# A change to a kernel

A Trainium2 kernel in Tile. Each change is traced through the code before it is run; then its result is given, and at the end why.

## The inputs

From the reference program:

~~~python
D_MODEL = 1024
BATCH = 1
SEQ = 2048
DEPTH = 1
DEC_BATCH = 8
DEC_SEQ = 16
PAST_LEN = 512
CHUNK = 64
M_HEADS = 4
M_HEAD_DIM = 128
M_WIDTH = M_HEADS * M_HEAD_DIM
A_Q_HEADS = 8
A_KV_HEADS = 2
A_HEAD_DIM = 64
A_GROUP = A_Q_HEADS // A_KV_HEADS
A_WIDTH = A_Q_HEADS * A_HEAD_DIM
KV_WIDTH = A_KV_HEADS * A_HEAD_DIM
MIX_WIDTH = M_WIDTH + A_WIDTH
IN_WIDTH = 4 * M_WIDTH + 2 * M_HEADS + A_WIDTH + 2 * KV_WIDTH
WINDOW = 128
WIN_CHUNKS = WINDOW // CHUNK
ROPE_THETA = 10000.0
D_FF = 2816
UP_WIDTH = 2 * D_FF
CONV_W = 3
LN_EPS = 1e-5
DEEPNORM_ALPHA = (2 * DEPTH) ** 0.25
DEEPNORM_BETA = (8 * DEPTH) ** -0.25
kernel_name = 'hybrid_mlstm_swa_convffn_stream_step'
_drawn_inputs = setup_inputs
def setup_inputs(seed: int = 0) -> dict:
    key = jax.random.key(seed)
    ks = jax.random.split(key, 24)
    def nrm(k, shape, scale):
        return jax.random.normal(k, shape, jnp.float32) * scale
    return {
        'x_prompt': nrm(ks[0], (BATCH, SEQ, D_MODEL), 1.0),
        'x_sample': nrm(ks[1], (DEC_BATCH, DEC_SEQ, D_MODEL), 1.0),
        'state_mlstm_C': nrm(ks[2], (DEPTH, DEC_BATCH, M_HEADS, M_HEAD_DIM, M_HEAD_DIM), 0.3),
        'state_mlstm_n': nrm(ks[3], (DEPTH, DEC_BATCH, M_HEADS, M_HEAD_DIM), 0.3),
        'state_mlstm_m': nrm(ks[4], (DEPTH, DEC_BATCH, M_HEADS), 1.0),
        'cache_swa_k': nrm(ks[5], (DEPTH, DEC_BATCH, WINDOW, A_KV_HEADS, A_HEAD_DIM), 1.0),
        'cache_swa_v': nrm(ks[6], (DEPTH, DEC_BATCH, WINDOW, A_KV_HEADS, A_HEAD_DIM), 1.0),
        'state_conv': nrm(ks[7], (DEPTH, DEC_BATCH, CONV_W - 1, UP_WIDTH), 1.0),
        'w_in': nrm(ks[8], (DEPTH, D_MODEL, IN_WIDTH), D_MODEL ** -0.5),
        'b_igate': nrm(ks[9], (DEPTH, M_HEADS), 0.1),
        'b_fgate': jnp.linspace(3.0, 6.0, M_HEADS, dtype=jnp.float32)[None, :] + nrm(ks[10], (DEPTH, M_HEADS), 0.1),
        'g_mlstm_norm': 1.0 + nrm(ks[11], (DEPTH, M_WIDTH), 0.02),
        'attn_sinks': nrm(ks[12], (DEPTH, A_Q_HEADS), 0.5),
        'w_out': nrm(ks[13], (DEPTH, MIX_WIDTH, D_MODEL), MIX_WIDTH ** -0.5 * DEEPNORM_BETA),
        'ln1_g': 1.0 + nrm(ks[14], (DEPTH, D_MODEL), 0.02),
        'ln1_b': nrm(ks[15], (DEPTH, D_MODEL), 0.02),
        'w_up': nrm(ks[16], (DEPTH, D_MODEL, UP_WIDTH), D_MODEL ** -0.5),
        'w_conv': nrm(ks[17], (DEPTH, CONV_W, UP_WIDTH), CONV_W ** -0.5),
        'b_conv': nrm(ks[18], (DEPTH, UP_WIDTH), 0.02),
        'w_down': nrm(ks[19], (DEPTH, D_FF, D_MODEL), D_FF ** -0.5 * DEEPNORM_BETA),
        'ln2_g': 1.0 + nrm(ks[20], (DEPTH, D_MODEL), 0.02),
        'ln2_b': nrm(ks[21], (DEPTH, D_MODEL), 0.02),
    }
def setup_inputs(seed=0):
    import zlib
    import numpy as np
    out = dict(_drawn_inputs(seed))
    spreads = {}
    factors = {'g_mlstm_norm': 21.665,
     'attn_sinks': 200.0,
     'ln1_g': 2.758,
     'ln1_b': 2.75,
     'b_conv': 6.948,
     'ln2_g': 25.864,
     'ln2_b': 24.016,
     'cache_swa_k': 6.852,
     'cache_swa_v': 5.457}
    for name, (base, spread) in spreads.items():
        noise = np.random.default_rng([zlib.crc32(name.encode()), seed]).standard_normal(out[name].shape)
        drawn = base * np.exp(spread * noise) if base else spread * noise
        out[name] = __import__('jax').numpy.asarray(drawn.astype(out[name].dtype))
    for name, factor in factors.items():
        out[name] = (out[name] * factor).astype(out[name].dtype)
    return out
~~~

## The kernel

This version passes the check below. Parts that the changes do not touch are left out, as marked.

~~~python
from contextlib import ExitStack, nullcontext
import numpy as np
import concourse.bass as bass
import concourse.tile as tile
from concourse import mybir
F32 = mybir.dt.float32
F32R = mybir.dt.float32r
AF = mybir.ActivationFunctionType
ALU = mybir.AluOpType
AX = mybir.AxisListType
P = 128
D = 1024
KD = D // P
SEQ = 2048
DB = 8
DS = 16
NPT = SEQ // P
NT = NPT + 1
TOK = NT * P
MH = 4
FF = 2816
NFF = FF // P
NUP = 2 * NFF
EPS = 1e-5
ALPHA = 2.0 ** 0.25
KSCALE = float(np.float32(128.0 ** -0.5))
NEG = -1e30
RING = 3
NBANKS = 5
HOLDS = {"pm": 6500, "pgr": 4000, "pnum": 5000, "ppo": 6500}
WB = 4
IBLOCKS = [[0, 1, 2, 3, 16], [4, 5, 6, 7], [8, 9, 10, 11], [12, 13, 14, 15]]
OBLOCKS = [[16, 0, 1], [2, 3, 4, 5], [6, 7, 8, 9], [10, 11, 12, 13], [14, 15]]
NG = 5
# ... lines 35 to 41 stand in the diff
DORDER = (1, 2, 4, 6, 5, 3, 7)
DLAST = (1, 2, 4, 6, 5, 7, 3)
DUNITS = [range(k, min(k + 2, NK2)) for k in range(0, NK2, 2)]
def _consts():
    c = {}
    c["ident"] = np.eye(P, dtype=np.float32)
    l = np.arange(P)
    c["mcau"] = np.where(l[:, None] <= l[None, :], 0.0, NEG).astype(np.float32)
    c["mblk"] = np.where((l[:, None] <= l[None, :]) & (l[:, None] // DS == l[None, :] // DS), 0.0, NEG).astype(np.float32)
    ch = l[:, None] // 64
    kc = l[None, :] // 64
    own = np.where(kc <= ch, 0.0, NEG)
    prev = np.where(kc >= ch, 0.0, NEG)
    c["mswa"] = np.concatenate([own, prev, own], 1).astype(np.float32)
    half = 32
    inv = (np.float32(10000.0) ** (-np.arange(half, dtype=np.float32) / np.float32(half))).astype(np.float32)
    pos = np.concatenate([np.arange(SEQ), 512 + np.tile(np.arange(DS), DB)]).astype(np.float32)
    ang = (pos[:, None] * inv[None, :]).astype(np.float32)
    rp = np.stack([np.cos(ang), -np.sin(ang), np.sin(ang)], 1).astype(np.float32)
    c["rope"] = rp.reshape(NT, P, 3, half).transpose(1, 0, 2, 3)
    sel = np.zeros((36, MH), np.float32)
    for h in range(MH):
        sel[h, h] = sel[32 + h, h] = -1.0
    c["sel"] = sel
    segs = np.ones((MH, P), np.float32)
    segs[:, ::DS] = 0.0
    rst = np.zeros((MH, P), np.float32)
    rst[:, ::DS] = -3e38
    c["seg"] = np.stack([np.zeros((MH, P), np.float32), segs, rst], 1)
    return c
def _layout(i):
    f = lambda n: np.asarray(i[n], dtype=np.float32)
    a = dict(_consts())
    x = np.concatenate([f("x_prompt")[0], f("x_sample").reshape(P, D)], 0)
    a["x"] = x.reshape(NT, P, D)
    a["xq"] = x[:SEQ].reshape(4, 2, HT, 2, 4, P).transpose(0, 3, 1, 5, 4, 2)
    a["xs"] = x[SEQ:].reshape(P, KD, P).transpose(2, 1, 0)
    w = f("w_in")[0]
    qa = w[:, 2056:2568].reshape(D, 2, 4, 64).transpose(0, 2, 1, 3).reshape(D, 512)
    qk = [np.concatenate([w[:, c:c + HT], w[:, 512 + c:512 + c + HT]], 1) for c in (0, HT)]
    wi = np.stack([*qk, qa, w[:, 1536:2048], w[:, 1024:1536]], 0)
    a["wi"] = wi.reshape(NG, 2, 4, P, 2, HT).transpose(0, 4, 1, 3, 2, 5)
    w4 = np.concatenate([w[:, 2052:2056], w[:, 2048:2052], w[:, 2568:2824]], 1)
    a["wg"] = w4.reshape(4, 2, P, 264).transpose(0, 2, 1, 3)
    wo = f("w_out")[0]
    wa = wo[512:].reshape(2, 4, 64, D).transpose(1, 0, 2, 3).reshape(512, D)
    wo = np.concatenate([wo[:512], wa], 0)
    a["wo"] = wo.reshape(4, 2, P, 2, 512).transpose(3, 0, 2, 1, 4)
    a["wup"] = f("w_up")[0].reshape(KD, P, NUP, P).transpose(2, 1, 0, 3)
    a["wdn"] = f("w_down")[0].reshape(NFF, P, D)
    a["cw"] = np.concatenate([f("w_conv")[0].reshape(3, NUP, P), f("b_conv")[0].reshape(1, NUP, P)], 0).transpose(2, 1, 0)
    a["sconv"] = f("state_conv")[0].reshape(DB, 2, NUP, P).transpose(3, 2, 0, 1)
    a["kcT"] = f("cache_swa_k")[0].reshape(DB, P, P).transpose(2, 0, 1)
    a["vc"] = f("cache_swa_v")[0].reshape(DB, P, P).transpose(1, 0, 2)
    c0 = f("state_mlstm_C")[0].transpose(2, 1, 0, 3)
    n0 = f("state_mlstm_n")[0].transpose(2, 1, 0)[..., None]
    a["cn0"] = np.concatenate([c0, n0], -1)
    a["m0"] = f("state_mlstm_m")[0].T
    gb = np.concatenate([f("b_fgate")[0], f("b_igate")[0]])
    a["gb"] = np.broadcast_to(gb, (P, 8))
    a["gm"] = f("g_mlstm_norm").reshape(MH, P).T
    sk = f("attn_sinks")[0].reshape(2, 4)
    a["sink"] = np.broadcast_to(sk.reshape(8), (P, 8))
    a["sinkx"] = np.repeat(sk.reshape(8), DS).reshape(P, 1)
    for n in ("ln1_g", "ln1_b", "ln2_g", "ln2_b"):
        a[n] = f(n)
    return {n: np.ascontiguousarray(v, dtype=np.float32) for n, v in a.items()}
OUTS = {
    "y": (NT, P, D),
    "cn_p": (P, MH, 129), "m_p": (MH, 1), "kv_p": (P, 256), "conv_p": (P, NUP, 2),
    "cn_s": (P, MH, DB, 129), "m_s": (MH, DB), "kv_s": (P, 256), "conv_s": (P, NUP, DB, 2),
}
def _results(r):
    C = np.ascontiguousarray
    y = r["y"].reshape(TOK, D)
    cp, cs = r["cn_p"], r["cn_s"]
    return (
        C(y[:SEQ].reshape(1, SEQ, D)), C(y[SEQ:].reshape(DB, DS, D)),
        C(cp[:, :, :128].transpose(1, 0, 2)[None, None]), C(cp[:, :, 128].T[None, None]),
        C(r["m_p"].reshape(1, 1, MH)),
        C(r["kv_p"][:, :128].reshape(1, 1, P, 2, 64)), C(r["kv_p"][:, 128:].reshape(1, 1, P, 2, 64)),
        C(r["conv_p"].transpose(2, 1, 0).reshape(1, 1, 2, 2 * FF)),
        C(cs[:, :, :, :128].transpose(2, 1, 0, 3)[None]), C(cs[:, :, :, 128].transpose(2, 1, 0)[None]),
        C(r["m_s"].T[None]),
        C(r["kv_s"][:, :128].reshape(1, DB, DS, 2, 64)), C(r["kv_s"][:, 128:].reshape(1, DB, DS, 2, 64)),
        C(r["conv_s"].transpose(2, 3, 1, 0).reshape(1, DB, 2, 2 * FF)),
# ... lines 128 to 162 left out
class Prog:
    def __init__(self, tc, a):
        self.tc, self.nc, self.a = tc, tc.nc, a
    def pool(self, name, bufs=1, space=None, **kw):
# ... lines 167 to 169 left out
    def split(self, hi, lo, src):
        nc = self.nc
        nc.scalar.copy(hi, src)
# ... lines 173 to 178 left out
    def run(self):
        PS = bass.MemoryType.PSUM
        nb = len(OBLOCKS)
        with ExitStack() as es:
# ... lines 183 to 206 left out
            for b in range(nb - 1):
# ... lines 208 to 215 left out
            dense = self.o_block(nb - 1)
# ... lines 217 to 234 left out
            self.f2, f2cm = enter("f2sb")
            self.f3, f3cm = enter("f3sb")
# ... lines 237 to 239 left out
            self.f2, f2cm = enter("dsb")
# ... lines 241 to 243 left out
    def setup(self):
# ... lines 245 to 258 left out
        self.zw = [dp.tile([4, P, 1024], F32, name=f"zw{j}") for j in range(NFF)]
        self.zc = [dp.tile([P, 2, len(FBLOCKS[0]) * P], F32, name=f"zc{j}") for j in range(NFF)]
        self.zM = [dp.tile([1, MH, P + 1], F32, name=f"zM{i}") for i in range(2)]
        self.zt = dp.tile([2, NK2, P, D], F32, name="zt")
        self.zf = [dp.tile([NFF, P, len(b) * P], F32, name=f"zf{i}") for i, b in enumerate(FBLOCKS)]
# ... lines 264 to 273 left out
    def i_begin(self):
        self.ib = [self.dps.tile([P, 512], F32, name="dps", tag="dps") for _ in range(3)]
        it = []
        nb = len(IBLOCKS)
        for b in range(nb):
# ... lines 279 to 283 left out
            for g in range(NG):
# ... lines 285 to 290 left out
                elif g + 1 < NG:
# ... lines 292 to 296 left out
            if b + 1 < nb:
# ... lines 298 to 300 left out
        for i in it:
            if i[0] == "p":
                uq.append(i)
            elif ("g", i[3], 0) not in uq:
# ... lines 305 to 308 left out
        self.us = self.ur = 0
# ... lines 310 to 319 left out
    def half(self, shape):
        n = self.halves[0]
        self.halves[0] += 1
        if self.extra is not None:
            e = (n - self.extra) % (2 * WB + 2)
            if e < 2:
                return self.wx.tile(shape, F32R, name="w", tag="wex", bufs=2)
        self.turn = 1 - self.turn
        return self.wp.tile(shape, F32R, name="w", tag=("wlo", "whi")[self.turn], bufs=WB)
# ... lines 329 to 343 left out
    def next_raw(self):
# ... lines 345 to 352 left out
        if u[0] == "p":
# ... lines 354 to 368 left out
            elif self.kept(u):
# ... lines 370 to 374 left out
        elif u[0] == "g":
# ... lines 376 to 381 left out
    def next_split(self):
        V = self.nc.vector
        if self.us >= self.ur:
            return False
        u = self.uq[self.us]
# ... lines 387 to 389 left out
        self.us += 1
        if u[0] == "g":
            e = self.raw_of.pop(u)
            w = self.half([P, 2, 2, 264])
# ... lines 394 to 397 left out
        hi, lo = self.half([P, 1024]), self.half([P, 1024])
# ... lines 399 to 401 left out
        elif u[0] == "p" and u[1] == 0:
# ... lines 403 to 410 left out
    def split_first(self, g, s, hi, lo):
        nc, V = self.nc, self.nc.vector
# ... lines 413 to 421 left out
        elif s == 6:
# ... lines 423 to 439 left out
        elif s in (3, 5, 4):
# ... lines 441 to 449 left out
    def x_steps(self, b, *steps):
        nc, V = self.nc, self.nc.vector
        r = lambda q: self.xr[b, q]
        for s in steps:
# ... lines 454 to 457 left out
            elif s == "t2":
                V.tensor_add(self.xt[0], self.xt[0], r(1))
            elif s == "t4":
                V.tensor_sub(r(4), r(3), self.xt[0])
                self.xt[1] = True
            elif s == "t1":
                V.tensor_sub(r(2), r(2), r(1))
            else:
# ... lines 466 to 468 left out
                for i in range(n):
                    k = slice(i * 4 // n, (i + 1) * 4 // n)
                    nc.scalar.copy(h[:, k], x[:, k])
                    V.tensor_sub(l[:, k], x[:, k], h[:, k].bitcast(F32))
    def x_single(self, *steps):
        nc, V = self.nc, self.nc.vector
        raw = self.single_raw
        for i in steps:
# ... lines 477 to 480 left out
            nc.scalar.copy(t[:, 0], src)
# ... lines 482 to 488 left out
    def i_dense(self):
        nc, a = self.nc, self.a
        nb = len(IBLOCKS)
# ... lines 492 to 520 left out
        after = None
        for item in self.items:
# ... lines 523 to 530 left out
            if item[0] == "t":
# ... lines 532 to 539 left out
                if ti == 1:
                    if b + 1 < nb:
# ... lines 542 to 545 left out
                elif ti == 3 and b or ti == 4:
# ... lines 547 to 565 left out
            if g == last and b + 1 < nb:
# ... lines 567 to 574 left out
            if g == last and b + 1 == nb and s in (7, 5, 2, 3):
# ... lines 576 to 578 left out
            if b >= nb // 2 and g < last:
# ... lines 580 to 584 left out
        self.logs_of(nb - 1)
# ... lines 586 to 624 left out
    def i_keys(self, b, ti, ps):
# ... lines 626 to 628 left out
        nc.scalar.copy(kv, ps[:, 8:264])
        nc.scalar.copy(self.gates[b][:, ti, :], ps[:, :8])
# ... lines 631 to 642 left out
    def i_out(self, b, g, i, j, src):
        nc = self.nc
        ev = src if i else self.zev()
        if g == 3:
            nc.scalar.activation(ev, src, AF.Tanh, scale=0.5)
            nc.vector.tensor_scalar_add(ev, ev, 1.0)
        elif not i:
            nc.scalar.copy(ev, src)
# ... lines 651 to 653 left out
    def i_after(self, b, g, s):
        nc, V = self.nc, self.nc.vector
        A, B, C = self.ib
        copy = lambda d, x: nc.scalar.activation(d, x, AF.Copy, scale=KSCALE) if g < 2 else nc.scalar.copy(d, x)
        def add(u):
            if g < 2:
                V.scalar_tensor_tensor(u, C, KSCALE, u, op0=ALU.mult, op1=ALU.add)
            else:
                V.tensor_add(u, C, u)
        if s == 1 and g == 0:
            return nc.scalar.copy(B, A).ins
        elif s == 6:
            self.u2 = self.zev()
            copy(self.u2, B)
        elif s == 2:
            self.i_out(b, g, 0, 0, A)
        elif s == 5:
            u4 = self.zev()
            copy(u4, B)
            add(u4)
            self.i_out(b, g, 1, 1, u4)
        elif s == 4:
            add(self.u2)
            self.i_out(b, g, 1, 0, self.u2)
            if b == 0:
                self.i_batch(g)
        elif s == 3:
            self.i_out(b, g, 0, 1, B)
            if g + 1 < NG:
                nc.scalar.copy(B, A)
    def i_batch(self, g):
# ... lines 685 to 688 left out
        if g == 2:
            nc.scalar.copy(ev, ps)
# ... lines 691 to 693 left out
        if g < 2:
            nc.scalar.copy(ev[:, :HT], ps[:, :HT])
            nc.scalar.activation(ev[:, HT:], ps[:, HT:], AF.Copy, scale=KSCALE)
            self.trans = g, ev
            return
        if g == 3:
            nc.scalar.activation(ev, ps, AF.Tanh, scale=0.5)
            nc.vector.tensor_scalar_add(ev, ev, 1.0)
        else:
            nc.scalar.copy(ev, ps)
        nc.sync.dma_start((self.zog, self.zv)[g - 3][t], ev)
    def i_transposes(self):
# ... lines 706 to 712 left out
        nc.scalar.copy(out, ps.rearrange("p a b -> p (a b)"))
# ... lines 714 to 718 left out
        nc, V = self.nc, self.nc.vector
# ... lines 720 to 734 left out
    def rope(self, A, t, nt):
        V = self.nc.vector
        n = A.shape[-1]
        B = self.mp.tile([P, 512], F32, name="rb", tag="rb", bufs=1)[:, :n]
        r, i0 = self.angles[t]
        cos, ms, sin = [r[:, i0:i0 + nt, i:i + 1, :] for i in range(3)]
        w = A.rearrange("p (t x d) -> p t x d", t=nt, d=32)
        h = lambda z, s: z.rearrange("p (t h s d) -> p t h s d", t=nt, s=2, d=32)[:, :, :, s]
        over = lambda z: z.to_broadcast([P, nt, n // (64 * nt), 32])
        V.tensor_mul(h(B, 0), h(A, 1), over(ms))
        V.tensor_mul(h(B, 1), h(A, 0), over(sin))
        V.tensor_mul(w, w, cos.to_broadcast([P, nt, n // (32 * nt), 32]))
        V.tensor_add(A, A, B)
# ... lines 748 to 754 left out
    def x_pair(self, b, p):
        nc, nb = self.nc, len(OBLOCKS)
# ... lines 757 to 765 left out
        nc.scalar.copy(h, raw)
# ... lines 767 to 794 left out
    def t_setup(self):
# ... lines 796 to 823 left out
        self.C = self.work("C", [P, MH, 129], bufs=2)
        nc.vector.memset(self.C, 0.0)
# ... lines 826 to 832 left out
    def gate_logs(self, b):
# ... lines 834 to 841 left out
        V = nc.vector
        V.scalar_tensor_tensor(e, x, -1.0, x, op0=ALU.mult, op1=ALU.min)
# ... lines 844 to 849 left out
        for c in (15.0, 13.0, 11.0, 9.0, 7.0, 5.0, 3.0):
            V.scalar_tensor_tensor(p, p, 1.0 / c, s2, op0=ALU.add, op1=ALU.mult)
        V.scalar_tensor_tensor(p, p, 1.0, s, op0=ALU.add, op1=ALU.mult)
        V.tensor_scalar_min(x, x, 0.0)
        V.scalar_tensor_tensor(x, p, -2.0, x, op0=ALU.mult, op1=ALU.add)
# ... lines 855 to 866 left out
    def y_row(self, i, b, M):
        self.nc.vector.scalar_tensor_tensor(self.ay[i][32:36], b, -1.0, M, op0=ALU.mult, op1=ALU.subtract)
# ... lines 869 to 886 left out
    def m_chain(self):
# ... lines 888 to 911 left out
        nc.sync.dma_start(self.a["cn_p"], self.C)
    def m_rows(self, t, b, ti):
        V = self.nc.vector
# ... lines 915 to 917 left out
        V.tensor_tensor_scan(bc, lf, self.seg[:, 0], 0.0, op0=ALU.add, op1=ALU.add)
        V.tensor_sub(a_, li, bc)
        V.tensor_tensor_scan(M, self.seg[:, 0], a_, self.mc, op0=ALU.add, op1=ALU.max)
# ... lines 921 to 951 left out
    def m_exps(self, dt, col):
        for h in range(MH):
            self.nc.scalar.activation(dt[:, h], dt[:, h], AF.Exp, bias=col[:, h:h + 1])
    def m_inter(self, wi):
        for h in range(MH):
            self.nc.scalar.activation(wi[:, h, :P], wi[:, h, :P], AF.Exp, bias=wi[:, h, P:], scale=-1.0)
# ... lines 958 to 971 left out
    def m_norm(self, num, emt, og):
        nc = self.nc
        V = nc.vector
# ... lines 975 to 984 left out
        for h in range(MH):
            V.scalar_tensor_tensor(hn[:, h], num[h // 2][:, h % 2, :P], mv[:, h, 0:1], og[:, h], op0=ALU.subtract, op1=ALU.mult)
# ... lines 987 to 993 left out
    def m_scaled(self, hn):
        hn, s, r = hn
        self.nc.vector.tensor_mul(s, s, r)
        for h in range(MH):
            self.nc.scalar.activation(hn[:, h], hn[:, h], AF.Copy, scale=s[:, h:h + 1])
# ... lines 999 to 1001 left out
    def m_out(self, t, hn):
# ... lines 1003 to 1007 left out
        for h in range(MH):
            nc.scalar.activation(mix[:, h], ps[:, h], AF.Copy, scale=self.gm[:, h:h + 1])
        self.mix_out(t, 0, mix)
    def m_tile(self, t, load):
        nc = self.nc
        V = nc.vector
# ... lines 1014 to 1033 left out
        for j in range(2):
            ps = self.bank([P, 2, 129], "pnum")
            for i in range(2):
                h = 2 * j + i
                nc.tensor.matmul(ps[:, i], sd[:, h], v1[:, h], start=True, stop=False)
                nc.tensor.matmul(ps[:, i], qk[:, h], self.C[:, h], start=False, stop=True)
            num.append(ps)
        Cn = self.work("C", [P, MH, 129], bufs=2)
        for j in range(2):
# ... lines 1043 to 1046 left out
            for i in range(2):
                h = 2 * j + i
                V.scalar_tensor_tensor(Cn[:, h], self.C[:, h], wi[:, h, P - 1:P], ps[:, i], op0=ALU.mult, op1=ALU.add)
        self.C = Cn
# ... lines 1051 to 1091 left out
    def swa(self, t):
        nc = self.nc
        V = nc.vector
# ... lines 1095 to 1110 left out
        def scores(j0):
# ... lines 1112 to 1120 left out
            for kvh in range(2):
                for j in range(2):
                    c = 2 * kvh + j
                    V.tensor_tensor_reduce(out=sc[:, c, :N], in0=ps[kvh][:, j, :nk].rearrange("p a b -> p (a b)"), in1=mask, scale=1.0, scalar=-3e38,
                                           op0=ALU.add, op1=ALU.max, accum_out=mx[:, c:c + 1])
            w = lambda x: x.rearrange("p (k j) -> p k j", k=2)
            V.scalar_tensor_tensor(w(mx), w(mx), -0.125, sink[1], op0=ALU.mult, op1=ALU.min)
            V.tensor_add(w(es), sink[0], w(mx))
            return sc, mx, es, sm
        def exps(sc, mx, es, sm):
            nc.scalar.activation(es, es, AF.Exp)
            for j in range(4):
                nc.scalar.activation(sc[:, j, :N], sc[:, j, :N], AF.Exp, bias=mx[:, j:j + 1], scale=0.125, accum_out=sm[:, j:j + 1])
        def divided(sc, mx, es, sm):
            V.tensor_add(sm, sm, es)
            V.reciprocal(sm, sm)
            for j in range(4):
                nc.scalar.activation(sc[:, j, :N], sc[:, j, :N], AF.Copy, scale=sm[:, j:j + 1])
# ... lines 1139 to 1152 left out
        for kt in range(nk + 1):
            new = self.work("pth", [P, 2, 512], bufs=2) if kt < nk else None
            for kvh in range(2) if kt < nk else ():
# ... lines 1156 to 1158 left out
                nc.scalar.copy(new[:, kvh], pp)
# ... lines 1160 to 1169 left out
        nc.scalar.copy(mix.rearrange("p a b -> p (a b)"), po)
        self.mix_out(t, 4, mix)
    def t_sample(self):
        nc, a = self.nc, self.a
        V = nc.vector
# ... lines 1175 to 1185 left out
        V.tensor_tensor_scan(bc, self.seg[:, 1], lf, 0.0, op0=ALU.mult, op1=ALU.add)
        V.tensor_sub(a_, li, bc)
        V.tensor_copy(ar, a_)
        V.tensor_max(ar[:, ::DS], ar[:, ::DS], self.m0)
        V.tensor_tensor_scan(M, self.seg[:, 2], ar, 0.0, op0=ALU.add, op1=ALU.max)
        ms = self.one("r_ms", [MH, DB])
        V.tensor_add(ms, bc[:, DS - 1::DS], M[:, DS - 1::DS])
        nc.sync.dma_start(a["m_s"], ms)
        b3 = lambda r: r.rearrange("p (b l) -> p b l", b=DB)
        V.tensor_sub(b3(x), b3(M), self.m0.rearrange("p (b o) -> p b o", o=1).to_broadcast([MH, DB, DS]))
# ... lines 1196 to 1215 left out
        def state(h):
            cn = self.work("qk" if h == 2 else "pth", [P, DB, 129], bufs=2, name="cns")
# ... lines 1218 to 1220 left out
        qm = [self.work("sc", [P, DB * P], bufs=2, name="qm") for i in range(2)]
# ... lines 1222 to 1225 left out
        last = lambda w, h, b0, n: w[:, h, DS - 1::DS].rearrange("p (b o) -> p b o", o=1)[:, b0:b0 + n].to_broadcast([P, n, 129])
        def weighted(h):
            vws = []
            for tag, b0 in zip((("qh", "ql", "qa"), ("mixa", "v1", "hn"))[h % 2], (0, 3, 6)):
                nb = min(3, DB - b0)
                vw = self.work(tag, [P, nb, 129], bufs=2 if tag == "v1" else 1, name="vws")
                V.tensor_mul(vw, v1[:, h:h + 1, :].to_broadcast([P, nb, 129]), last(dt, h, b0, nb))
                vws.append((vw, b0, nb))
            return vws
        vws = weighted(0)
        for j in range(2):
            ps = self.bank([P, 2, 129], "pnum")
            for i in range(2):
# ... lines 1239 to 1243 left out
                dg = bass.AP(q.tensor, q.offset, [list(q.ap[0]), [P + DS, DB], [1, DS]])
                V.tensor_copy(dg, b3(qw[:, h]))
                nc.tensor.matmul(ps[:, i], sd[:, h], v1[:, h], start=True, stop=False)
                for bb in range(DB):
                    nc.tensor.matmul(ps[:, i], q[:, bb * P:(bb + 1) * P], cn[:, bb], start=False, stop=bb == DB - 1)
                nc.gpsimd.tensor_mul(cn, cn, last(wi, h, 0, DB))
                for vw, b0, nb in vws:
                    pc = self.bank([P, 3, 129], "pcs")
                    nc.tensor.matmul(pc[:, :nb].rearrange("p b e -> p (b e)"), ktok[:, h], vw.rearrange("p b e -> p (b e)"), start=True, stop=True)
                    V.tensor_add(cn[:, b0:b0 + nb], cn[:, b0:b0 + nb], pc[:, :nb])
# ... lines 1254 to 1266 left out
    def swa_cache(self, half):
        nc, a = self.nc, self.a
        HB = DB // 2
        bs = slice(half * HB, half * HB + HB)
# ... lines 1271 to 1275 left out
    def swa_sample(self, load, kvc):
        nc, a = self.nc, self.a
        V = nc.vector
# ... lines 1279 to 1281 left out
        qs = self.work("qh", [P, DB, 64], name="qs")
        V.tensor_copy(qs.rearrange("p b (j l) -> p j b l", j=4), pq.rearrange("p j (b l) -> p j b l", b=DB))
# ... lines 1284 to 1287 left out
        NK = P + DS
        HB = DB // 2
        sk = self.sinkx.to_broadcast([P, HB])
        for half in range(2):
            bs = slice(half * HB, half * HB + HB)
            kc, vc = kvc
            vn = self.work("pth", [DS, HB, P], bufs=2, name="vn")
            nc.sync.dma_start(vn, self.zkv[t][half * 64:half * 64 + 64, P:].rearrange("(b l) e -> l b e", b=HB))
            sc = self.work("sc", [P, HB, NK], bufs=2, name="scs")
            mx, es, sm = [self.work(n, [P, HB], bufs=2) for n in ("amx", "aes", "asm")]
            for b0 in (0, 2):
                ps = self.bank([P, 2, NK], "pscs")
                for i in range(2):
                    b = half * HB + b0 + i
                    for kvh in range(2):
                        rs = slice(64 * kvh, 64 * kvh + 64)
                        nc.tensor.matmul(ps[rs, i, :P], qs[rs, b], kc[rs, b0 + i], start=True, stop=True)
                        nc.tensor.matmul(ps[rs, i, P:], qs[rs, b], ks[rs, b * DS:(b + 1) * DS], start=True, stop=True)
                V.tensor_reduce(mx[:, b0:b0 + 2], ps, axis=AX.X, op=ALU.max)
                V.tensor_copy(sc[:, b0:b0 + 2], ps)
            V.scalar_tensor_tensor(mx, mx, 0.125, sk, op0=ALU.mult, op1=ALU.max)
# ... lines 1309 to 1311 left out
            for b in range(HB):
                nc.scalar.activation(sc[:, b], sc[:, b], AF.Exp, bias=mx[:, b:b + 1], scale=0.125, accum_out=sm[:, b:b + 1])
# ... lines 1314 to 1319 left out
            pp2 = self.bank([DS, HB, P], "ppt2")
# ... lines 1321 to 1323 left out
            nc.scalar.copy(pts[:, 0], pp)
            nc.scalar.copy(pts[:DS, 1], pp2)
            yield 860, 2500
            for kvh in range(2):
                po = self.bank([64, HB, 64], "ppo")
                cs = slice(64 * kvh, 64 * kvh + 64)
                for b in range(HB):
                    nc.tensor.matmul(po[:, b], vc[:, b, cs], pts[:, 0, b, cs], start=True, stop=False)
                    nc.tensor.matmul(po[:, b], vn[:, b, cs], pts[:DS, 1, b, cs], start=False, stop=True)
                (V.tensor_copy if kvh else nc.scalar.copy)(
                    mix[cs].rearrange("p j (b l) -> p j b l", b=DB)[:, :, bs], po.rearrange("p b (j l) -> p j b l", j=4))
            if half == 0:
                kvc = self.swa_cache(1)
            yield 1900, 500 if half else 7000
        self.mix_out(t, 4, mix)
    def norm_last(self, y, g, bb, dst, st):
        nc, V = self.nc, self.nc.vector
        mv, s = self.stats(y, st)
        for c in (slice(0, 512), slice(512, 1024)):
            V.scalar_tensor_tensor(y[:, c], y[:, c], mv[:, 0:1], g[:, c], op0=ALU.subtract, op1=ALU.mult)
        for c in (slice(0, 512), slice(512, 1024)):
            V.scalar_tensor_tensor(y[:, c], y[:, c], s[:, 0:1], bb[:, c], op0=ALU.mult, op1=ALU.add)
            nc.sync.dma_start(dst[:, c], y[:, c])
    def stats(self, y, st=None):
        nc = self.nc
        V = nc.vector
        half = st is not None
        if not half:
# ... lines 1352 to 1354 left out
        for i in range(half, 2):
# ... lines 1356 to 1360 left out
    def norm(self, y, g, bb, z):
        V = self.nc.vector
# ... lines 1363 to 1365 left out
        mv, s = self.stats(y, st)
        yield
        V.scalar_tensor_tensor(y, y, mv[:, 0:1], g, op0=ALU.subtract, op1=ALU.mult)
        yield
        V.scalar_tensor_tensor(y, y, s[:, 0:1], bb, op0=ALU.mult, op1=ALU.add)
        self.nc.sync.dma_start(z, y)
    def o_setup(self):
        self.ln1, self.norms, self.ynext = [], [], []
        for n in ("ln1_g", "ln1_b"):
            t = self.mp.tile([P, D], F32, name="o_" + n, tag="o_" + n)
            self.nc.sync.dma_start(t, self.a[n].to_broadcast([P, D]))
            self.ln1.append(t)
    def o_x(self, t):
        y = self.xp.tile([P, D], F32, name="ymix", tag=("oh1", "ol1", "oh2", "ol2")[self.ny % 4], bufs=1)
        self.ny += 1
        self.nc.sync.dma_start(y, self.a["x"][t])
        return y
    def o_block(self, b):
        nc, nb = self.nc, len(OBLOCKS)
        tiles = OBLOCKS[b]
        ys = self.ynext + [self.o_x(t) for t in tiles[len(self.ynext):]]
        self.ynext = []
        outs = [self.fp.tile([P, D], F32, name="ymix", tag="hst", bufs=2) for _ in tiles] if b == nb - 1 else ys
        for hf in range(2):
            c = slice(hf * 512, hf * 512 + 512)
            steps = 0
            for cost, ti, ps in self.group(b, tiles, 8 * b + 4 * hf, hf == 1):
                yield cost
                if ps is None:
                    steps += 1
                    if hf and b + 1 < nb and steps == 8 * len(tiles) - 6:
                        self.ynext = [self.o_x(t) for t in OBLOCKS[b + 1][:2]]
                    if steps % 2 == 0 and self.norms and next(self.norms[0], self) is self:
                        del self.norms[0]
                    if hf == 0 and b and self.sums < NK2 and steps in (2, 14, 20):
                        self.d_sums(self.sums, (2, 14, 20).index(steps))
                        self.sums += steps == 20
                    continue
                y = outs[ti]
                nc.vector.scalar_tensor_tensor(y[:, c], ys[ti][:, c], ALPHA, ps, op0=ALU.mult, op1=ALU.add)
                if hf and b < nb - 1:
                    self.norms.append(self.norm(y, *self.ln1, self.zh[tiles[ti]]))
        assert b < nb - 1 or self.sums == NK2
        self.late = list(zip(outs, tiles))
    def late_done(self, dense):
        for i, cost in enumerate(dense):
            if i == 12:
                self.i_done = len(IBLOCKS)
            yield cost
    def o_late(self):
        nc, V = self.nc, self.nc.vector
        st = []
        for y, t in self.late:
            st.append(self.stats(y))
            yield
        for hf in range(2):
            c = slice(hf * 512, hf * 512 + 512)
            gb = self.f3.tile([P, 2, 512], F32, name="lnp", tag="th", bufs=1)
            for i, n in enumerate(("ln1_g", "ln1_b")):
                nc.sync.dma_start(gb[:, i], self.a[n][:, c].to_broadcast([P, 512]))
            yield
            yield
            for (y, t), (mv, s) in zip(self.late, st):
                V.scalar_tensor_tensor(y[:, c], y[:, c], mv[:, 0:1], gb[:, 0], op0=ALU.subtract, op1=ALU.mult)
                V.scalar_tensor_tensor(y[:, c], y[:, c], s[:, 0:1], gb[:, 1], op0=ALU.mult, op1=ALU.add)
                if hf:
                    nc.sync.dma_start(self.zh[t], y)
                yield
    def f_setup(self):
        nc, a, fp = self.nc, self.a, self.fp
        one = lambda n, sh, dt=F32: fp.tile(sh, dt, name=n, tag=n, bufs=1)
        self.cw = one("cw", [P, NUP, 4])
        nc.sync.dma_start(self.cw, a["cw"])
        nc.vector.tensor_scalar_mul(self.cw[:, :NFF], self.cw[:, :NFF], 0.5)
# ... lines 1440 to 1451 stand in the diff
        tiles = FBLOCKS[b]
        hs = {}
        tags = ["hst", "hst"] if b else ["hh1", "hl1", "hh7", "hl7", "hh6", "hl6"]
        def load(ti):
            if ti < len(tiles):
                tag = tags[ti] if ti < len(tags) else "hst"
                hs[ti] = fp.tile([P, D], F32, name="hst", tag=tag, bufs=2 if tag == "hst" else 1)
                (nc.sync if b else nc.scalar).dma_start(hs[ti], self.zh[tiles[ti]])
        for ti in range(len(tags)):
            load(ti)
        yield
        for ti in range(len(tiles)):
            for i in range(2):
                ps = self.fup.tile([P, 4, P], F32, name="fht", tag="fht", bufs=2)
                for k in range(4):
                    nc.tensor.transpose(ps[:, k], hs[ti][:, (4 * i + k) * P:(4 * i + k + 1) * P], self.ident)
                nc.scalar.copy(R[:, 4 * i:4 * i + 4, ti * P:(ti + 1) * P], ps)
                if i == 1:
                    load(ti + len(tags))
                yield
    def f_tokens(self, b, *steps):
        V = self.nc.vector
        R, W = self.hraw[b], len(FBLOCKS[b]) * P
        h = W // 2
        r1, r2, r3, r4 = R[:, :4, :h], R[:, :4, h:W], R[:, 4:, :h], R[:, 4:, h:W]
        src = {1: r1, 7: r2, 6: r2, 2: r3, 5: r1, 3: r4, 4: r3}
        for s in steps:
            if s == "t1":
                V.tensor_sub(r1, r2, r1)
            elif s == "t3":
                V.tensor_sub(r2, r4, r2)
            elif s == "t2":
                V.tensor_sub(r2, r4, r1)
            elif s == "t4":
                V.tensor_sub(r3, r3, r2)
            else:
                pool = self.fp if s in (1, 7, 6) else self.f3 if s == 4 else self.f2
                hi = pool.tile([P, 4, 384], F32R, name=f"hh{s}", tag=f"hh{s}", bufs=1)
                lo = pool.tile([P, 4, 384], F32R, name=f"hl{s}", tag=f"hl{s}", bufs=1)
                self.split(hi[:, :, :h], lo[:, :, :h], src[s])
                self.hc[b, s] = hi[:, :, :h], lo[:, :, :h]
    def f_slot(self, dt=F32R):
        self.slot = (self.slot + 1) % 10
        if self.slot < 8:
            return self.wp.tile([P, KD, P], dt, name="uw", tag=("whi", "wlo")[self.slot % 2], bufs=WB)
        return self.wx.tile([P, KD, P], dt, name="uw", tag="wex", bufs=2)
    def f_raw(self, b, j):
        nc = self.nc
        v, g = [self.wp.tile([P, KD, P], F32, name=n, tag="wraw", bufs=4) for n in ("wv", "wg")]
        nc.sync.dma_start(v, self.a["wup"][j])
        if b == 0:
            nc.sync.dma_start(g, self.a["wup"][NFF + j])
        else:
            nc.sync.dma_start(g[:, 4:], self.a["wup"][NFF + j][:, 4:])
        self.wr[b, j] = v, g
    def f_next(self):
        nc, V = self.nc, self.nc.vector
        if self.made >= len(self.seq):
            return False
        b, j, s = self.seq[self.made]
        self.made += 1
        if s == 1:
            if (b, j) not in self.wr:
                self.f_raw(b, j)
            if b == 0:
                v, g = self.wr[b, j]
                s12, s34 = self.f_slot(F32), self.f_slot(F32)
                V.tensor_add(s12[:, :4], g[:, :4], g[:, 4:])
                V.tensor_sub(s34[:, :4], v[:, :4], g[:, :4])
                V.tensor_sub(s12[:, 4:], s12[:, :4], v[:, :4])
                V.tensor_sub(s34[:, 4:], v[:, 4:], s12[:, 4:])
                self.wr[b, j] = v, g, s12, s34
        if s == 5 and (b, j) != (len(FBLOCKS) - 1, NFF - 1):
            self.f_raw(b + (j + 1) // NFF, (j + 1) % NFF)
        w = self.f_slot().rearrange("p (i k) m -> p i k m", i=2)
        i = SUMS.index(s) if s in SUMS else None
        keep = None if i is None else self.zw[j][i].rearrange("p (i k m) -> p i k m", i=2, k=4)
        if b and i is not None:
            nc.sync.dma_start(w.bitcast(F32), keep)
        else:
            r = self.wr[b, j]
            q = {1: lambda: r[0][:, :4], 2: lambda: r[0][:, 4:], 4: lambda: r[1][:, 4:], 5: lambda: r[2][:, :4],
                 6: lambda: r[2][:, 4:], 7: lambda: r[3][:, :4], 3: lambda: r[3][:, 4:]}[s]()
            self.split(w[:, 0], w[:, 1], q)
            if i is not None:
                nc.sync.dma_start(keep, w.bitcast(F32))
        self.wc[b, j, s] = w[:, 0], w[:, 1]
        return True
    def f_ups(self, n):
        nc = self.nc
        self.sconv, self.convs = [self.f3.tile([P, 2, NFF, DB, 2], F32, name=n_, tag=n_, bufs=1) for n_ in ("sconv", "convs")]
        for _ in range(AHEAD - n):
            self.f_next()
        nc.sync.dma_start(self.sconv, self.a["sconv"].rearrange("p (v j) b r -> p v j b r", v=2))
        self.banks = [[pool.tile([P, 512], F32, name=n, tag=n) for _ in range(3)] for pool, n in ((self.fup, "fup"), (self.dps, "dps"))]
        self.f_tokens(0, 2)
        late = self.o_late()
        nb = len(FBLOCKS)
        nxt = None
        for i, (b, j, s) in enumerate(self.seq):
            if s == 6 and j == 6 and b + 1 < nb:
                nxt = self.f_hT(b + 1)
            if i in (0, 4):
                self.f_written(i // 4, (b, j, s))
            self.f_product(b, j, s)
            while self.made < min(i + 1 + (AHEAD if b == 0 else AHEAD + 2), len(self.seq)):
                self.f_next()
            self.f_after(b, j, s)
            if i < 4:
                self.f_tokens(0, *((5,), (3,), ("t4",), (4,))[i])
            if j >= 2 and s in (6, 5):
                next(late, None)
            if nxt and s in (6, 5):
                next(nxt, None)
            if b + 1 < nb and j == NFF - 1:
                if s == 1:
                    for _ in nxt:
                        pass
                    nxt = None
                self.f_tokens(b + 1, *{1: (1, "t1", "t3"), 7: (7, "t2"), 6: (6,), 2: (2,), 5: (5, "t4"), 3: (3,), 4: (4,)}[s])
            if b == nb - 1 and j == NFF - 3 and s == 6:
                self.d_begin()
            if b == nb - 1 and j == NFF - 1 and s not in (1, 7):
                self.d_weights()
                if s != 4:
                    self.d_tokens()
        nc.sync.dma_start(self.a["conv_p"], self.prev.rearrange("p v j r -> p (v j) r"))
        nc.sync.dma_start(self.a["conv_s"], self.convs.rearrange("p v j b r -> p (v j) b r"))
    def f_written(self, i, product):
        self.nc.tensor.matmul(self.banks[i][1], self.wc[product][0][:, 0], self.hc[0, 1][0].rearrange("p k m -> p (k m)")[:, :512],
                              start=True, stop=True, skip_group_check=True)
    def f_product(self, b, j, s):
        h = len(FBLOCKS[b]) * P // 2
        ps = self.banks[j % 2][{1: 0, 2: 0, 6: 1, 5: 1, 3: 1, 7: 2, 4: 2}[s]][:, :h]
        wh, wl = self.wc.pop((b, j, s))
        hh, hl = self.hc[b, s]
        mm = self.nc.tensor.matmul
        for k in range(4):
            for i, (l, r) in enumerate(((wh, hh), (wh, hl), (wl, hh))):
                mm(ps, l[:, k], r[:, k], start=s in (1, 7) and k == 0 and i == 0, stop=k == 3 and i == 2, skip_group_check=True)
    def f_after(self, b, j, s):
        nc, f2 = self.nc, self.f2
        V, S = nc.vector, nc.scalar
        W = len(FBLOCKS[b]) * P
        h = W // 2
        has_s = NPT in FBLOCKS[b]
# ... lines 1598 to 1643 stand in the diff
        self.f_gate(c, b, j, WP, n)
        i = (b - 1) * NFF + j
        i = i if i < 18 else i - 6 if 24 <= i < 28 else None
        if b and i is not None:
            W0 = len(FBLOCKS[0]) * P
            c = self.f3.tile([P, 2, 768], F32, name="cc", tag="cc", bufs=2)[:, :, :W0]
            nc.sync.dma_start(c, self.zc[i])
            self.f_gate(c, 0, i, W0, W0)
    def f_gate(self, c, b, j, WP, n):
        nc, V = self.nc, self.nc.vector
        W = len(FBLOCKS[b]) * P
        th = self.f3.tile([P, 768], F32, name="th", tag="th", bufs=1)[:, :n]
        nc.scalar.activation(th, c[:, 1], AF.Tanh, scale=0.5)
        V.scalar_tensor_tensor(th, th, 1.0, c[:, 1], op0=ALU.add, op1=ALU.mult)
        V.tensor_mul(c[:, 0], th, c[:, 0])
        nc.sync.dma_start(self.zf[b][j, :, :WP], c[:, 0, :WP])
        if n > WP:
            nc.sync.dma_start(self.zf[b][j, :, WP:].rearrange("p (b l) -> p b l", b=DB),
                              c[:, 0, WP:].rearrange("p (b l) -> p b l", b=DB)[:, :, 2:])
    def d_begin(self):
        nb = len(FBLOCKS)
        self.dseq = [(b, s, u) for b in range(nb) for s in (DLAST if b == nb - 1 else DORDER) for u in range(len(DUNITS))]
        self.dw, self.df, self.dr, self.in_down = {}, {}, {}, False
        self.nw = self.nt = self.ring = 0
        self.dq = {}
        nu = len(DUNITS)
        for u in range(nu):
            self.d_load(0, 1, u)
            for b in range(nb):
                n = 7 * nu * b + u
                for q, at in ((1, n - 2 * nu + 4), (2, n - nu + 4), (3, n + 4), (4, n + 4)):
                    if b or q > 2:
                        self.dq.setdefault(at, []).append((b, q, u))
    def d_shape(self, b):
        n = len(FBLOCKS[b])
        return n // 2 * P, (n % 2) * P
    def d_load(self, b, q, u):
        h, one = self.d_shape(b)
        if u == 0:
            pool, tag = (self.fp, "hraw") if q == 1 else (self.f2, f"r{q}")
            self.dr[b, q] = pool.tile([P, NK2, 384], F32, name=f"r{q}", tag=tag, bufs=1)
        r = self.dr[b, q]
        k0 = 0 if q in (1, 3) else NK2
        c0 = 0 if q in (1, 2) else h
        ks = slice(DUNITS[u][0], DUNITS[u][-1] + 1)
        z = self.zf[b][k0:k0 + NK2][ks].rearrange("k p m -> p k m")
        self.nc.sync.dma_start(r[:, ks, :h], z[:, :, c0:c0 + h])
        if one and q in (1, 2):
            self.nc.sync.dma_start(r[:, ks, h:h + one], z[:, :, 2 * h:])
    def d_weights(self):
        if self.nw >= len(self.dseq):
            return
        b, s, u = self.dseq[self.nw]
        self.nw += 1
        ks = DUNITS[u]
        m, k0, c0 = {1: (None, 0, 0), 2: (None, NK2, 0), 3: (None, NK2, 512), 5: (0, 0, 0), 7: (0, 0, 512), 4: (1, 0, 0), 6: (1, 0, 512)}[s]
        src = self.a["wdn"] if m is None else self.zt[m]
        src = src[k0 + ks[0]:k0 + ks[-1] + 1, :, c0:c0 + 512].rearrange("k p n -> p k n")
        n = len(ks) * 512
        raw = self.wp.tile([P, 1024], F32, name="wraw", tag="wraw", bufs=4)
        hi, lo = [self.f_slot().rearrange("p a b -> p (a b)") for _ in range(2)]
        v = lambda t: t[:, :n].rearrange("p (a b) -> p a b", b=512)
        self.nc.sync.dma_start(v(raw), src)
        self.split(hi[:, :n], lo[:, :n], raw[:, :n])
        self.dw[b, s, u] = v(hi), v(lo)
    def d_tokens(self):
        if self.nt >= len(self.dseq):
            return
        V = self.nc.vector
        b, s, u = self.dseq[self.nt]
        self.nt += 1
        h, one = self.d_shape(b)
        ks = slice(DUNITS[u][0], DUNITS[u][-1] + 1)
        n = len(DUNITS[u])
# ... lines 1718 to 1735 left out
    def f_downs(self):
        nc, a, f2 = self.nc, self.a, self.f2
        V, S = nc.vector, nc.scalar
# ... lines 1739 to 1753 left out
        nb, nu = len(FBLOCKS), len(DUNITS)
# ... lines 1755 to 1767 left out
        def after(s, p):
            ps = banks[role[s][2 if p == np_ else p]]
            ta, tb = (tiles[2 * np_], None) if p == np_ else (tiles[p], tiles[np_ + p])
            if s == 1:
                S.copy(banks[role[6][2 if p == np_ else p]], ps)
            elif s == 2:
                add(ta, 0, ps, True)
                if ta == last_tile:
                    V.bn_stats(st[:, 0], ys[ta][:, :512])
            elif s in (4, 6):
                add(tb, 0, ps, s == 4)
            elif s == 5 and tb is not None:
                add(tb, 1, ps, True)
            elif s == 7:
                add(tb, 0, ps, False)
                add(tb, 1, ps, False)
                pending.append(finish(tb, b, s))
            elif s == 3:
                add(ta, 1, ps, True)
                pending.append(finish(ta, b, s))
        def add(t, half, ps, first):
            y = ys[t][:, half * 512:half * 512 + 512]
            if first:
                V.scalar_tensor_tensor(y, y, ALPHA, ps, op0=ALU.mult, op1=ALU.add)
            else:
                V.tensor_add(y, y, ps)
        def finish(t, b, step):
            if b == nb - 1 and step == 3:
# ... lines 1796 to 1800 left out
            V.scalar_tensor_tensor(y, y, mv[:, 0:1], g, op0=ALU.subtract, op1=ALU.mult)
            yield
            V.scalar_tensor_tensor(y, y, sc[:, 0:1], bb, op0=ALU.mult, op1=ALU.add)
            (nc.sync if b == nb - 1 else nc.gpsimd).dma_start(a["y"][t], y)
        pending = []
        for g, (b, s, u) in enumerate(self.dseq):
# ... lines 1807 to 1810 left out
            if 0 <= u - 2 < len(ts):
                t = ts[u - 2]
                ys[t] = f2.tile([P, D], F32, name="yacc", tag="yacc", bufs=6)
# ... lines 1814 to 1819 left out
            last = b == nb - 1 and s == DLAST[-1]
# ... lines 1821 to 1823 left out
            elif u == 0:
# ... lines 1825 to 1827 left out
            elif u == nu - 1:
# ... lines 1829 to 1856 left out
~~~

## The check

Each version is built for the chip and then run in the instruction-level simulator with its race detector on. The run must end, and the outputs must be finite and agree with the reference within bounds. A version can fail by a data race, a semaphore race, a deadlock, NaN or inf, wrong values, a read of memory that it has not written, or a refusal by the build. The simulator fills memory that was never written with NaN and refuses most reads of bytes that still belong to an earlier tile. Tile gives a tile its slot at its first write; tiles of one tag take their slots in the order in which the code first writes them, while other ready work may be reordered; a deadlock over slots is found when the kernel is built.

## Change 1, to the kernel above

~~~diff
--- before.py
+++ after.py
@@ -35,7 +35,7 @@
 KEPT = 2
 HT = 2 * P
 FBLOCKS = [[0, 1, 2, 3, 4, 5], [6, 7, 8, 9, 10, 11], [12, 13, 14, 15, 16]]
-ORDER = ((0, 6), (0, 2), (0, 5), (1, 1), (0, 3), (1, 7), (0, 4))
+ORDER = ((0, 6), (-1, 4), (0, 2), (0, 5), (1, 1), (1, 7), (0, 3))
 SUMS = (6, 5, 7, 3)
 AHEAD = 6
 NK2 = NFF // 2
@@ -1440,12 +1440,13 @@
         self.prev = one("prev", [P, 2, NFF, 2])
         nc.vector.memset(self.prev, 0.0)
         self.hraw, self.hc, self.wr, self.wc = {}, {}, {}, {}
-        self.slot, self.made = -1, 0
+        self.slot, self.made, self.u2 = -1, 0, {}
         nb = len(FBLOCKS)
         pairs = [(b, j) for b in range(nb) for j in range(NFF)]
         self.seq = [(0, 0, 1), (0, 0, 7)]
         for g in range(len(pairs)):
-            self.seq += [(*pairs[g + d], s) for d, s in ORDER if g + d < len(pairs)]
+            self.seq += [(*pairs[g + d], s) for d, s in ORDER if 0 <= g + d < len(pairs)]
+        self.seq[-3:] = [(nb - 1, NFF - 1, s) for s in (5, 2, 3, 4)]
     def f_hT(self, b):
         nc, fp = self.nc, self.fp
         self.hraw[b] = R = fp.tile([P, KD, 768], F32, name="hraw", tag="hraw", bufs=1)
@@ -1598,46 +1599,49 @@
         WP = W - P if has_s else W
         n = WP + (DB * (DS + 2) if has_s else 0)
         A, B, C = [x[:, :h] for x in self.banks[j % 2]]
+        dec = lambda z: z[:, m:].rearrange("p (b l) -> p b l", b=DB)
+        sam = lambda u: u[:, 2 + WP:2 + n].rearrange("p (b l) -> p b l", b=DB)
+        m = WP - h
+        half = lambda v: f2.tile([P, 770], F32, name=f"u{v}", tag=f"u{v}", bufs=1)
         if s == 1:
             S.copy(B, A)
-            return
-        if s == 7:
-            return
-        if s == 6:
-            u = f2.tile([P, 2, 770], F32, name="u", tag="u", bufs=1)
-            self.u = u, *[f2.tile([P, 384], F32, name=m, tag=m, bufs=1)[:, :h] for m in ("u2", "u4")]
-        u, u2, u4 = self.u
-        us = u[:, :, 2 + WP:2 + n].rearrange("p v (b l) -> p v b l", b=DB) if has_s else None
-        m = WP - h
-        dec = lambda z: z[:, m:].rearrange("p (b l) -> p b l", b=DB)
-        if s == 6:
+        elif s == 6:
+            self.u2[j % 2] = u2 = f2.tile([P, 384], F32, name="ua", tag="ua", bufs=2)[:, :h]
             S.copy(u2, B)
         elif s == 2:
-            S.copy(u[:, 0, 2:2 + h], A)
+            self.uv = half(0)
+            S.copy(self.uv[:, 2:2 + h], A)
         elif s == 5:
+            self.ug = u = half(1)
+            u4 = f2.tile([P, 384], F32, name="ub", tag="ub", bufs=1)[:, :h]
             S.copy(u4, B)
-            V.tensor_add(u[:, 1, 2 + h:2 + WP], C[:, :m], u4[:, :m])
+            V.tensor_add(u[:, 2 + h:2 + WP], C[:, :m], u4[:, :m])
             if has_s:
-                V.tensor_add(us[:, 1, :, 2:], dec(C), dec(u4))
+                V.tensor_add(sam(u)[:, :, 2:], dec(C), dec(u4))
         elif s == 3:
-            S.copy(u[:, 0, 2 + h:2 + WP], B[:, :m])
+            S.copy(self.uv[:, 2 + h:2 + WP], B[:, :m])
             if has_s:
-                S.copy(us[:, 0, :, 2:], dec(B))
-        if s != 4:
+                S.copy(sam(self.uv)[:, :, 2:], dec(B))
+        elif s == 4:
+            V.tensor_add(self.ug[:, 2:2 + h], C, self.u2[j % 2])
+        if s not in (3, 4):
             return
-        V.tensor_add(u[:, 1, 2:2 + h], C, u2)
-        nc.gpsimd.tensor_copy(u[:, :, 0:2], self.prev[:, :, j])
+        v, u = (0, self.uv) if s == 3 else (1, self.ug)
+        if v == 0:
+            self.cc = self.f3.tile([P, 2, 768], F32, name="cc", tag="cc", bufs=2)
+        c = self.cc[:, :, :n]
+        nc.gpsimd.tensor_copy(u[:, 0:2], self.prev[:, v, j])
         if has_s:
-            nc.gpsimd.tensor_copy(us[:, :, :, 0:2], self.sconv[:, :, j])
-        c = self.f3.tile([P, 2, 768], F32, name="cc", tag="cc", bufs=2)[:, :, :n]
-        for v in range(2):
-            w = [self.cw[:, v * NFF + j, i:i + 1] for i in range(4)]
-            S.activation(c[:, v], u[:, v, 2:2 + n], AF.Identity, bias=w[3], scale=w[2])
-            for i in (1, 0):
-                V.scalar_tensor_tensor(c[:, v], u[:, v, i:i + n], w[i], c[:, v], op0=ALU.mult, op1=ALU.add)
-        nc.gpsimd.tensor_copy(self.prev[:, :, j], u[:, :, WP:WP + 2])
+            nc.gpsimd.tensor_copy(sam(u)[:, :, 0:2], self.sconv[:, v, j])
+        w = [self.cw[:, v * NFF + j, i:i + 1] for i in range(4)]
+        S.activation(c[:, v], u[:, 2:2 + n], AF.Identity, bias=w[3], scale=w[2])
+        for i in (1, 0):
+            V.scalar_tensor_tensor(c[:, v], u[:, i:i + n], w[i], c[:, v], op0=ALU.mult, op1=ALU.add)
+        nc.gpsimd.tensor_copy(self.prev[:, v, j], u[:, WP:WP + 2])
         if has_s:
-            nc.gpsimd.tensor_copy(self.convs[:, :, j], us[:, :, :, DS:])
+            nc.gpsimd.tensor_copy(self.convs[:, v, j], sam(u)[:, :, DS:])
+        if v == 0:
+            return
         if b == 0:
             nc.sync.dma_start(self.zc[j], c)
             return
~~~

### Trace

**Step 1. The diff in order.**
- `ORDER`: product 4 of pair g-1 now follows product 6 of pair g; 7 of g+1 now precedes 3 of g.
- `f_setup`: adds `self.u2 = {}`, guards `0 <= g + d`, and rewrites the last three entries of `self.seq`.
- `f_after`: the tile `u` [P,2,770] becomes tags `u0` and `u1` of [P,770]; `u2` becomes tag `ua` (bufs=2) and `u4` becomes `ub`. `cc` is held in `self.cc`. The convolution of half 0 runs at s=3 and that of half 1 at s=4.

**Step 2. The sequence by hand.**
- Indices 0 and 1 are (0,0,1) and (0,0,7).
- g=0 skips d=-1 and gives 6 (i=2), 2 (i=3), 5 (i=4), (0,1,1) at i=5, (0,1,7) at i=6, (0,0,3) at i=7.
- g=1 gives (0,1,6) at 8, (0,0,4) at 9, then 2, 5, 1, 7, 3.
- g=65 appends 6, 4 of pair 64, 2, 5, 3. The slice `[-3:]` drops 2, 5, 3 and puts 5, 2, 3, 4.

Every pair gets its seven products once. `f_product` pops each weight once, so none is missing.

**Step 3. Does any PSUM bank get reused too early?** Banks go by `j % 2`. NFF=22 is even, so parity alternates across blocks too.
- Bank C of g+1 restarts at (g+1,7) with `start` set. Its last user is (g-1,4), issued in iteration g before it.
- (g,5) reads C as product 7 alone, and (g,4) accumulates later, in iteration g+1.
- Bank B is overwritten by `S.copy(B, A)` at (g+1,1). Its earlier user is (g-1,3), issued in iteration g-1.
- A restarts at (g+1,1), after (g-1,2) was copied.

Each group stays whole, and the semaphores between PE, ACT and DVE come from the builder.

**Step 4. Are the written-bits of B still set before product 6 accumulates on a copied value?** The Trainium skill's PSUM page says that ScalarE writes do not set these bits. `if i in (0, 4): self.f_written(i // 4, (b, j, s))` runs at i=0 for banks[0][1] and at i=4 for banks[1][1]. Index 4 is still (0,0,5), whose weight is not yet popped, and (0,1,1) comes at i=5. The dummy matmul covers 512 columns, and no product on B ever has `start`. The bits hold.

**Step 5. Tokens at a block boundary.** Products of j=21 in order are 1, 7, 6, 2, 5, 3, 4, the relative order that `f_tokens` needs: t1 and t3 after 1, t2 after 7, t4 after 5.
- (b+1,0,6) comes before (b,21,4). Its operand `hc[b+1,6]` is made after (b,21,6).
- `hc[b+1,3]` is made after (b,21,3), before (b+1,0,3).
- `hc[b+1,4]` is made after (b,21,4), which is the last reader of the old `hh4`. (b+1,0,4) follows in the next iteration.
- (b,20,3) and (b,20,4) both precede the replacement of `hh3` and `hh4`.

In block 0, hc[0,3] and hc[0,4] are made at i=1 and i=3, and are used at i=7 and i=9.

**Step 6. Does a raw weight tile lose its slot before product 4 splits it?** Tag `wraw` has 4 slots, two per pair. `f_raw` for g+1 is called at (g,5). The split for (g-1,4) is made just before (g,2), so pair g-1 is done. Pairs g and g+1 fill the four slots.

**Step 7. `f_slot` in block 0, where `s34(g)` lives longer.** Number the allocations: s12(g)=0, s34(g)=1, (g,1)=2, (g,7)=3, (g-1,3)=4, (g,6)=5, (g-1,4)=6, (g,2)=7, (g,5)=8, s12(g+1)=9, s34(g+1)=10, (g+1,1)=11, (g+1,7)=12, (g,3)=13. The last reader of s34(g) is allocation 13, while allocation 11 is ten places on from it. Can this become a cycle?
- In `whi` or `wlo`, the long holders of one tag are s34(g) and s12(g+1), two of four. The others leave as earlier products finish.
- In `wex` with s34(g) at slot 8: allocation 11 takes the slot of (g,1). Allocation 12 waits for the split of 13, which is in `whi`, or for product (g+1,1).
- With s12(g) at 8 and s34(g) at 9: s34(g+1) takes the slot of s12(g) once (g,5) is split, and allocation 11 waits for the split of 13. Allocation 13 is in `wlo`, whose slot from (g,7) is free after that product. It needs neither 11 nor 12.

`whi`, `wlo` and `wex` keep first-write order only within themselves, so the split of 13 may go first. No cycle forms.

**Step 8. The new tiles in `f_after`.**
- `ua`: (g+1,6) takes the second slot while (g,4) still needs the first. (g+2,6) comes after (g,4). The dictionary key `j % 2` matches this.
- `u0`: made at (g,2), last read at (g,3), remade at (g+1,2).
- `u1`: made at (g,5), last read at (g,4), which precedes (g+1,5).
- `self.cc`: made at (g,3), and only (g+1,6) lies between it and (g,4). The load of `zc` goes to a local `c`, not to `self.cc`.

In the tail order 5, 2, 3, 4 both halves exist before they are used.

**Step 9. Are all columns that the convolution reads written?**
- Block 0: h=384, WP=n=768, m=384. Columns 2..386 and 386..770 come from the copies or adds, and 0..2 from `self.prev[:, v, j]`.
- Block 2: W=640, h=320, WP=512, m=192, n=656. `sam(u)` covers 514..658, 144 columns as 8 by 18. Positions 2.. come from `dec` (128 columns) and 0..2 from `sconv`.

The lambda `dec` uses `m`, assigned before any call. `prev` is memset, then read and updated per v; (b+1,j,3) comes long after (b,j,4). GpSimd touches only SBUF here, and each VectorE add has one PSUM input.

**Step 10. The downstream hand-over.** `zc[21]` is written at (0,21,4) and its load comes far into block 2 (i=27, j=5). `d_begin` at (2,19,6) follows the last `zf[0]` write, at (2,5,4). At j=21, `d_weights` runs after 6, 5, 2, 3, 4, five times as before, and `d_tokens` four times. Part of `d_tokens` is left out, so its tags cannot be checked against the exchange of 5 and 2.

**Step 11. Space and names.** The tiles grow by 384 floats, 1536 bytes per partition before padding; the total cannot be formed. The earlier phase also uses `self.u2`, but `i_after` assigns it at s=6 before use at s=4. The call site of `f_setup` is not printed.

**Step 12. Weighing.** No fault follows from the printed lines. The riskiest access is the late `V.tensor_add(self.ug[:, 2:2 + h], C, self.u2[j % 2])`, closed by `tag="ua", bufs=2` together with the order that puts (g-1,4) before (g+1,7). What remains open is the unseen space and `d_tokens`. The forecast is that the version passes.

Verdict before the run: it passes the check (chance of passing: 83 in 100).

### Result

The version passed the check.

## Why change 1 passed

A near version read memory that it had not written, or went out of bounds:

~~~text
RuntimeError: Attempt to read data for sbuf tensor convs_12025 (id: 1578) accessed memory that's potentially conflicting with
  - oh_10302 (line 765, 
~~~

From that version to this one:

~~~diff
--- before.py
+++ after.py
@@ -1447,7 +1447,5 @@
         for g in range(len(pairs)):
             self.seq += [(*pairs[g + d], s) for d, s in ORDER if 0 <= g + d < len(pairs)]
-        e = (nb - 1, NFF - 1)
-        self.seq[-3:] = [(*e, s) for s in (5, 2, 3, 4)][-3:]
-        self.seq[-4:] = [(*e, s) for s in (5, 2, 3, 4)]
+        self.seq[-3:] = [(nb - 1, NFF - 1, s) for s in (5, 2, 3, 4)]
     def f_hT(self, b):
         nc, fp = self.nc, self.fp
~~~

The easiest break is the tail of `self.seq`. With the `d, s` pairs of `ORDER` now including `(-1, 4)`, the last trip (g=65) appends (65,6), (64,4), (65,2), (65,5), (65,3), where 64 is block 2, j=20. `self.seq[-3:] = [(nb - 1, NFF - 1, s) for s in (5, 2, 3, 4)]` replaces only the last three, so (64,4) stays and all 66 pairs keep seven products, 462 in all.

The near version first set `[-3:]` to 2, 3, 4. Its second line `self.seq[-4:]` then covered (64,4) as well, leaving 461 entries. For block 2, j=20, s=4 never ran, so `nc.gpsimd.tensor_copy(self.convs[:, v, j], sam(u)[:, :, DS:])` never ran with v=1. Those 16 floats per partition of `convs` stayed unwritten, and the final `conv_s` DMA reads the whole tile. The message says a read of `convs_12025` met bytes of `oh_10302`; it is cut off, so that the reader is this DMA is likely.

The rule is the checker's: it refuses most reads of bytes that still belong to an earlier tile. That each product must occur once comes from the code. The lost product's other writes, such as the one to `zf[2][20]`, are not made either.

On a chip. No chip run of this version is shown, and a pass in the simulator leaves that open.

The trace in hindsight. The forecast was right. Step 2 decided it: it wrote out the last trip and saw that `[-3:]` drops 2, 5, 3 and leaves product 4 of pair 64, so that no product is missing. Step 10 left `d_tokens` open, and Step 11 left the total space and the call site of `f_setup` open; the pass settles these for the checker.

To carry over. When a schedule table gains a negative offset and the tail is patched by slice, write out the last trip and check that every pair still gets each product exactly once, including the previous pair's entry just outside the slice.
